# A change to a kernel

A Trainium2 kernel in raw Bass. Each change is traced through the code before it is run; then its result is given, and at the end why.

## The inputs

From the reference program:

~~~python
D_MODEL = 1024
BATCH = 1
SEQ = 256
DEPTH = 2
ATTN_HEADS = 16
HEAD_DIM = 64
ATTN_WIDTH = ATTN_HEADS * HEAD_DIM
IDX_HEADS = 8
IDX_DIM = 64
IDX_SCALE = (IDX_HEADS ** -0.5) * (IDX_DIM ** -0.5)
TOPK_MAX = 256
Q_BLOCK = 128
ROPE_THETA = 10000.0
D_INNER = 2 * D_MODEL
SSM_HEAD_DIM = 64
SSM_HEADS = D_INNER // SSM_HEAD_DIM
SSM_GROUPS = 4
HEADS_PER_GROUP = SSM_HEADS // SSM_GROUPS
D_STATE = 128
SSM_CONV = 4
SSM_CHUNK = 256
XBC_WIDTH = D_INNER + 2 * SSM_GROUPS * D_STATE
D_FF = 2816
FFN_CONV = 3
EPS = 1e-6
SPLITS = (ATTN_WIDTH, ATTN_WIDTH, ATTN_WIDTH, IDX_HEADS * IDX_DIM, IDX_DIM, IDX_HEADS,
          D_INNER, XBC_WIDTH, SSM_HEADS, D_MODEL, D_MODEL)
IN_WIDTH = sum(SPLITS)
SPLIT_POINTS = tuple(int(v) for v in np.cumsum(SPLITS)[:-1])
MLA_HEADS = 8
MLA_NOPE = 64
MLA_ROPE = 32
MLA_QK = MLA_NOPE + MLA_ROPE
MLA_V = 64
MLA_Q_RANK = 384
MLA_KV_RANK = 256
ROPE_BASE = 10000.0
GLA_HEADS = 4
GLA_DK = 64
GLA_DV = 128
GLA_GATE_RANK = 16
GLA_TAU = 16.0
def setup_inputs(seed=0):
    out = dict(first_inputs(seed))
    for name, value in second_inputs(seed + 1).items():
        if name != "x":
            out[name + "_2"] = value
    return out
def setup_inputs(seed=0):
    import zlib
    import numpy as np
    out = dict(_drawn_inputs(seed))
    spreads = {}
    factors = {'q_norm_g': 6.884,
     'k_norm_g': 6.712,
     'ssm_conv_b': 8.0,
     'd_skip': 3.078,
     'ffn_conv_b': 8.0,
     'norm1_g_2': 3.066,
     'mla_q_norm_g_2': 8.0,
     'mla_kv_norm_g_2': 8.0,
     'mla_q_head_g_2': 8.0,
     'mla_k_head_g_2': 8.0,
     'gla_b_gate_2': 3.114,
     'gla_out_g_2': 6.472,
     's5_lam_re_2': 64.0,
     's5_lam_im_2': 24.192,
     's5_b_re_2': 33.864,
     's5_b_im_2': 34.128,
     's5_c_re_2': 34.016,
     's5_c_im_2': 34.672,
     's5_log_dt_2': 25.488,
     's5_b_glu_2': 62.724,
     'gate_b_2': 8.0,
     'norm2_g_2': 4.225}
    for name, (base, spread) in spreads.items():
        noise = np.random.default_rng([zlib.crc32(name.encode()), seed]).standard_normal(out[name].shape)
        drawn = base * np.exp(spread * noise) if base else spread * noise
        out[name] = __import__('jax').numpy.asarray(drawn.astype(out[name].dtype))
    for name, factor in factors.items():
        out[name] = (out[name] * factor).astype(out[name].dtype)
    return out
~~~

## The kernel

This version passes the check below. Parts that the changes do not touch are left out, as marked.

~~~python
from contextlib import ExitStack
import numpy as np
import concourse.bass as bass
from concourse import mybir
F32 = mybir.dt.float32
F32R = mybir.dt.float32r
I32 = mybir.dt.int32
ACT = mybir.ActivationFunctionType
ALU = mybir.AluOpType
T = 256
NEG = -1e30
GONE = -3e38
# ... lines 13 to 137 left out
def stage_c(l):
# ... lines 139 to 151 left out
    uv = [native_group("v2", l, j, "mla_w_ukv_2", 2, [[(128 * (4 * j + h) + 64, 64) for h in range(4)]], "ckv",
                       "native tokens") for j in range(2)]
    g = [groups_of("g%d" % i, l, w, 8, 2736 + 1024 * i, 8, "h") for i in range(3)]
    b = [groups_of("b%d" % i, l, "w_br_%s_2" % nm, 4, 0, 8, src)
         for i, (nm, src) in enumerate((("mla", "mla"), ("gla", "gla"), ("s5", "glu")))]
# ... lines 157 to 162 left out
STAGES = [(stage_a, 0), (stage_b, 0), (stage_a, 1), (stage_b, 1), (stage_c, 0), (stage_d, 0), (stage_c, 1),
          (stage_d, 1)]
class Plan:
    def __init__(self):
# ... lines 167 to 169 left out
        for st, (build, l) in enumerate(STAGES):
            self.base.append(len(self.units))
            first = len(self.groups)
            for g in build(l):
                g.stage = st
                banks = (0, 1, 2, 3, 6, 7) if build in (stage_b, stage_d) else (0, 1)
                g.bank = banks[(len(self.groups) - first) % len(banks)]
                g.before = prev.get(g.bank)
                prev[g.bank] = g
                for x in g.units:
                    x.group, x.stage, x.i = g, st, len(self.units)
                    x.offset = offset
                    offset += 128 * x.nk * x.n
                    x.split = not (isinstance(x.mode, str) and x.mode.startswith("native"))
                    x.half = None
                    if x.split:
                        x.half = nsplit % NHALF
                        x.half_before = by_half.get(x.half)
                        by_half[x.half] = x.i
                        nsplit += 1
                    self.units.append(x)
                g.units[0].first = g.units[-1].last = True
                g.end = g.units[-1].i
                self.groups.append(g)
        self.base.append(len(self.units))
        self.opens = set(self.base[:8]) | {g.units[0].i for g in self.groups
                                           if g.kind == "res" and g.gi == 0 and g.stage in (0, 2, 4, 6)}
        self.words = offset
        self.ended = {g.end: g for g in self.groups}
        for st in range(8):
            [g for g in self.groups if g.stage == st][-1].closing = True
        self.closing = [[g for g in self.groups if g.stage == st][-1] for st in range(8)]
        for x in self.units:
# ... lines 203 to 209 stand in the diff
    def inc(self, *key, by=1):
        self.n += by
        if key:
            assert self.counted == (key in self.at) and (not self.counted or self.at[key] == self.n), key
            self.at[key] = self.n
        return self.sem
    def __call__(self, *key):
        return (self.sem, self.at[key]) if self.counted else (self.sem, 1)
    def now(self):
        return self.sem, self.n
class Count:
    def then_inc(self, *a):
        return self
    def nothing(self, *a, **k):
        return self
    wait_ge = matmul = transpose = activation = tensor_tensor = tensor_scalar = scalar_tensor_tensor = nothing
    tensor_copy = tensor_tensor_reduce = tensor_tensor_scan = max = match_replace = reciprocal = memset = nothing
    dma_start = add_instruction = nothing
class Prog:
    def __init__(self, eng):
        self.eng, self.seen = eng, {}
    def wait_ge(self, *events):
        for sem, value in events:
            if self.seen.get(sem.name, 0) < value:
                self.eng.wait_ge(sem, value)
                self.seen[sem.name] = value
class Lane:
    def __init__(self, sig, name, banks, scratch):
        self.b, self.s = banks, scratch
        self.P, self.A, self.V, self.G = (sig(f"{name}_{e}") for e in ("tensor", "scalar", "vector", "gpsimd"))
def turn_ticks(first, n, num, den):
    return [first + (num * i) // den for i in range(n)]
A_TICKS = {
    "dt": [7, 8],
    "attn0": [5, 7, 9, 11, 13, 15, 17, 19, 21, 23, 25, 27, 29, 31, 33, 35, 39, 41, 43, 45, 47, 51, 53, 55, 57, 59, 61,
              63, 65, 67, 69, 71],
    "attn1": [5, 7, 9, 11, 13, 15, 18, 20, 22, 24, 31, 33, 35, 37, 39, 41, 43, 45, 47, 49, 51, 55, 57, 59, 61, 63, 65,
              67, 69, 71, 73, 75],
    "ssd": [9, 11, 13] + [17, 19, 21, 23, 25, 27] + [29, 31, 33, 35, 37, 39] + [45, 47, 49, 51, 53, 55]
           + [57, 59, 61, 63, 65, 67] + [69],
    "gate0": [76, 78, 80], "gate1": [80, 82, 84], "gate2": [84, 86, 88], "gate3": [88, 90, 92],
# ... lines 251 to 262 stand in the diff
S5_TICKS = {stage_b: [5, 10, 15, 20, 24, 28, 32, 36] + turn_ticks(46, 25, 17, 25),
            stage_d: [3, 6, 10, 14, 18, 22, 26, 30] + turn_ticks(34, 25, 26, 25)}
def program(nc, io):
    plan = Plan()
    units = plan.units
    ctx = ExitStack()
    with ctx:
        def sb(name, shape, dt=F32):
            return ctx.enter_context(nc.sbuf_tensor(name, shape, dt))
        def sem(name):
            return ctx.enter_context(nc.semaphore(name))
        sigs = []
        def sig(name):
            sigs.append(Sig(sem(name)))
            return sigs[-1]
        COL, NCOL = vec_columns()
        CON, NCON = const_columns()
        XT = sb("XT", [128, 8, T])
        WH = sb("WH", [128, NHALF, SLOT], F32R)
        WL = sb("WL", [128, NHALF, SLOT], F32R)
        cst = sb("cst", [128, NCON])
        cols = sb("cols", [128, NCOL + 30])
        rows = sb("rows", [128, 128])
        trig = sb("trig", [128, 2, T])
        mod = sb("mod", [128, 2, 48])
        nsc = sb("nsc", [128, 16])
        small_at = int(nc.sbuf_base)
        small = sb("small", [128, 1200])
        csr = nc.alloc_sbuf_tensor_at("csr", [128, T], F32R, offset=small_at + 4 * 400)
        picks = sb("picks", [128, 32], F32R)
# ... lines 293 to 302 left out
        scr = sb("scr", [128, 9, 512])
        bank = [ctx.enter_context(nc.psum_tensor(f"bank{i}", [128, 512], F32)) for i in range(8)]
        def con(name, a=0, b=None, rows_=128):
            o, k = CON[name]
            return cst[0:rows_, o + a:o + (k if b is None else b)]
# ... lines 308 to 317 left out
        def v2(ap, n=2):
            return ap.rearrange("p (a b) -> p a b", a=n)
# ... lines 320 to 328 left out
        GA, GM, MS = ar(oGA, 8, T), ar(oGM, 8, T), ar(oMS, 512)
# ... lines 330 to 333 left out
        for nm, n in (("QH", 2048), ("KH", 2048), ("VV", 1024), ("OA", 1024), ("CQ", 768), ("CKV", 512), ("GQ", 512),
                      ("GK", 512), ("BC", 512), ("GV", 1024), ("GR", 1024), ("EB", 512), ("KT", 512), ("KET", 512),
                      ("AT", 1024), ("SF", 1536), ("SU", 1024), ("free", 256), ("C0", 512), ("CS", 2048),
# ... lines 337 to 346 left out
        SU, U = ar(a2["SU"], 4, T), ar(a2["U"], 16, 64)
# ... lines 348 to 354 left out
        trig_flat = trig[:, :, :].rearrange("p a b -> p (a b)")
# ... lines 356 to 366 left out
        LA, LB = Lane(sig, "lane_a", bank[2:4], [scr[:, 0, :], scr[:, 1, :]]), Lane(
            sig, "lane_b", bank[4:6], [scr[:, 2, :], scr[:, 3, :]])
        LC = Lane(sig, "lane_c", bank[6:8], [scr[:, 4, :], scr[:, 5, :], scr[:, 6, :]])
# ... lines 370 to 375 left out
        unit_done = sig("unit_done")
        hi_done, lo_vector, lo_gpsimd = sig("hi_done"), sig("lo_vector"), sig("lo_gpsimd")
        ev_scalar, ev_vector = sig("bank_scalar"), sig("bank_vector")
# ... lines 379 to 382 left out
        def bank_free(g):
            engines = [ev_vector, ev_scalar] if g.kind == "pe" else [ev_vector if g.kind in FREED_BY_VECTOR else ev_scalar]
            return [s(*g.key, g.stage) for s in engines]
# ... lines 386 to 400 left out
        for st, (build, l) in enumerate(STAGES):
            for table, of in ((A_TICKS, stage_a), (C_TICKS, stage_c)):
                if build is of:
# ... lines 404 to 406 left out
        for l in range(2):
            st = 3 + 2 * l
            for s in S5_TICKS[STAGES[st][0]]:
# ... lines 410 to 418 left out
        def sync_program(e):
# ... lines 420 to 429 left out
            dst = io["out"].rearrange("p (a b) -> p a b", b=T)
            for gi in range(4):
                p.wait_ge(ev_vector("res", 1, gi, 7))
                e.dma_start(dst[:, 2 * gi:2 * gi + 2, :], XT[:, 2 * gi:2 * gi + 2, :]).then_inc(
                    out_done.inc("out", gi, by=16), 16)
            p.wait_ge(out_done("out", 3))
        def tensor_program(e):
# ... lines 437 to 496 left out
            def pair_pe(L, l, pr, before, bi, q, k, v, v_ready):
                p.wait_ge(L.V("k", l, bi))
                if before is not None:
# ... lines 500 to 523 left out
            def steps(l):
                p.wait_ge(ev_scalar("dt", l, 0, 2 * l))
                for t in range(2):
                    ins = e.transpose(LC.b[0][:, 64 * t:64 * t + 40], scr[0:40, 4, 128 * t:128 * t + 128],
# ... lines 528 to 593 left out
            def gla(l):
# ... lines 595 to 661 left out
            def heads(l, par):
                L = (LB, LA)[par]
                m = 4 + l
                p.wait_ge(LC.A("y5", l, 0))
# ... lines 666 to 671 left out
                for pr, before in ((par, None), (par + 2, par)):
                    yield from pair_pe(L, m, pr, before, par + 2, lambda h: QH[:, h, :], lambda h: KH[:, h, :],
                                       lambda h, t: VV2[:, t, 64 * h:64 * h + 64],
                                       ev_scalar("v2", l, 1, 4 + 2 * l))
# ... lines 676 to 680 left out
            def s5(l):
# ... lines 682 to 694 left out
                def kernel_(ts):
                    for t in ts:
                        ins = mm(LB.b[1][:, 32 * t:32 * t + 32],
                                 [(PADB[i][:, t, :], C0[:, i, t, :].unsqueeze(1).to_broadcast([128, 2, 16]))
                                  for i in range(2)])
                    ins.then_inc(L.P.inc(*(("kernel", l) if ts[-1] == 15 else ())), 1)
                def y(h, b, ns):
                    xr, xi = (v2(x, 8) for x in S5_TILES[h][1:3])
                    for n in ns:
                        t = 8 * h + n
                        mm(b[:, 64 * n:64 * n + 64], [(TM[:, t, :], U[:, t, :])], start=(n == 0), stop=False)
                        ins = mm(b[:, 64 * n + 1:64 * n + 64], [(PADC[0][:, t, :], xr[:, n, 0:63]),
                                                               (PADC[1][:, t, :], xi[:, n, 0:63])],
                                 start=False, stop=(n == 7))
                    ins.then_inc(L.P.inc(*(("y5", l, h) if ns[-1] == 7 else ())), 1)
                yield
                yield
                p.wait_ge(L.A("pad", l, 0))
                turned(0, 0)
                turned(0, 1)
                yield
                p.wait_ge(L.A("pad", l, 1), L.A("bt", l, 0, 0))
                turned(1, 0)
                p.wait_ge(L.A("bt", l, 0, 1))
                turned(1, 1)
                yield
                p.wait_ge(L.V("c0", l))
                kernel_(range(0, 4))
                yield
                p.wait_ge(L.A("bt", l, 1, 0), L.V("u", l, 1))
                inputs(0, range(0, 4))
                yield
                inputs(0, range(4, 8))
                yield
                kernel_(range(4, 8))
# ... lines 730 to 741 stand in the diff
                p.wait_ge(L.V("states", l, 0), L.A("tm", l), L.A("cw", l, 0), L.A("cw", l, 1), L.V("km", l))
                for n in range(4):
                    y(0, LB.b[1], range(2 * n, 2 * n + 2))
                    yield
                p.wait_ge(L.V("turned", l, 1), L.V("states", l, 1))
                for n in range(4):
                    y(1, L.b[0], range(2 * n, 2 * n + 2))
                    yield
                for i in range(7):
                    yield
            def empty(n):
                for i in range(n):
                    yield
            SOURCE = {"h": (HTH, HTL), "m": (HTH, HTL), "m2": (HTH, HTL), "o": (OTH, OTL), "y": (XCH, XCL),
                      "f1": FFP[0], "f2": FFP[1], "mla": (BRH[0], BRL[0]), "gla": (BRH[1], BRL[1]),
                      "s5": (BRH[2], BRL[2]), "glu": (GOH, GOL)}
            def chunk_ready(x, k):
                l = x.group.l
                if x.src == "h":
                    return h_ready(x.stage, k)
                if x.src == "m":
                    return ev_vector("mixlo", l, k // 2)
                if x.src == "m2":
                    return ev_vector("mergelo", l, k // 2)
                if x.src == "o":
                    return LA.V("olo", l, k // 2)
                if x.src == "y":
                    return (LA, LB)[k // 4 % 2].V("ylo", l, k // 4, k // 2 % 2)
                if x.src == "f1":
                    return ev_vector("fflo", l, k)
# ... lines 772 to 775 left out
                if x.src == "gla":
# ... lines 777 to 825 left out
            def opening(xs):
# ... lines 827 to 831 left out
                for k in range(8):
                    p.wait_ge(chunk_ready(xs[0], k))
                    for x in xs:
# ... lines 835 to 837 left out
                        alone = x is xs[2]
# ... lines 839 to 844 left out
            make = {"attn0": lambda l: attn(l, LA, 0), "attn1": lambda l: attn(l, LB, 1), "ssd": ssd, "dt": steps,
                    "gate0": lambda l: gate(l, 0), "gate1": lambda l: gate(l, 1), "gate2": lambda l: gate(l, 2),
                    "gate3": lambda l: gate(l, 3), "cuto": lambda l: empty(2), "gla": gla, "norms": norms,
                    "heads0": lambda l: heads(l, 0), "heads1": lambda l: heads(l, 1), "cutm": lambda l: empty(1),
                    "key": key, "s5": s5, "s5set": lambda l: empty(33)}
            live = {}
            for u in range(len(units) + 1):
                g = plan.ended.get(u - 3)
                if g and g.kind == "res" and g.gi == 2 and g.stage < 7:
                    p.wait_ge(norm_vector("sq", g.stage + 1, 2))
                    sums(5, square_sum, g.stage + 1, start=True)
# ... lines 856 to 868 left out
        S5_TILES = [(scr[:, 4, :], scr[:, 5, :], scr[:, 6, :], trig_flat),
                    (scr[:, 4, :], trig_flat, scr[:, 8, :], scr[:, 7, :])]
        def square_tile(c):
            return scr[:, 5 + c // 2 % 2, T * (c % 2):T * (c % 2) + T]
        square_sum = scr[:, 8, 0:T]
        def urgent(g):
            return (g.kind in ("so", "b2") and g.gi == 3) or g.kind == "glu"
        def residual_ready(st, c):
            l = STAGES[st - 1][1]
            return ev_vector("res", l, c // 2, st - 1) if c % 2 else ev_vector("half", l, c // 2, st - 1)
        def norm_tile(c):
            return scr[:, c // 2, T * (c % 2):T * (c % 2) + T]
        rstd = scr[:, 7, 0:T]
        def scalar_program(e):
            p = Prog(e)
            table = [None, 0]
            def act(out, a, func, bias=None, scale=None, accum=None):
                need = act_set(func)
                if need is not None and need != table[0]:
# ... lines 888 to 891 left out
                if func is None:
                    return None
                kw = {}
                if bias is not None:
                    kw["bias"] = bias
                if scale is not None:
                    kw["scale"] = scale
                if accum is not None:
                    kw["accum_out"] = accum
                return e.activation(out, a, func, **kw)
            def hi(x):
                p.wait_ge(weights_in[x.i % NSLOT](x.i))
                if x.half_before is not None:
                    p.wait_ge(unit_done(x.half_before))
                act(half(WH, x), raw(x), ACT.Copy).then_inc(hi_done.inc(x.i), 1)
            def rsqrt(out, src, n, S, *key, rows_=128):
                act(out, src, ACT.Ln, scale=1.0 / n, bias=con("eps", rows_=rows_)).then_inc(S.inc(), 1)
                p.wait_ge(S.now())
                act(out, out, ACT.Exp, scale=-0.5).then_inc(S.inc(*key), 1)
            def boundary(st):
                l, ab = STAGES[st][1], st < 4
# ... lines 913 to 932 left out
            def evac(g, s):
                k, l, gi = g.key
                ps, st = bank[g.bank], g.stage
                plain = {"iq": (IQ, "pair"), "q": (Q, "pair"), "k": (K, "pair"), "su": (SU, "pair"), "gq": (GQ, "pair"),
                         "gk": (GK, "pair"), "ckv": (CKV, "pair"), "v": (VV, "tokens"), "gv": (GV, "tokens"),
                         "v2": (VV2, "tokens")}
                if s == 0:
                    p.wait_ge(unit_done(g.end))
                if s == 0 and k in plain:
                    dst, how = plain[k]
                    if how == "pair":
                        ins = act(dst[:, 2 * gi:2 * gi + 2, :], v2(ps[:, :]), ACT.Copy)
                    else:
                        ins = act(dst[:, :, 256 * gi:256 * gi + 256], v2(ps[:, :]), ACT.Copy)
                    ins.then_inc(ev_scalar.inc(k, l, gi, st), 1)
                elif s == 0 and k == "dt":
                    act(scr[0:40, 4, 0:T], ps[0:40, 0:T], ACT.Copy).then_inc(ev_scalar.inc(k, l, gi, st), 1)
# ... lines 950 to 960 left out
                elif s == 0 and k in ("ga", "gm"):
                    dst = (GA if k == "ga" else GM)[:, 2 * gi:2 * gi + 2, :]
                    act(dst, v2(ps[:, :]), ACT.Tanh, scale=0.5).then_inc(ev_scalar.inc(k, l, gi, st), 1)
                elif s == 0 and k == "z":
                    if gi >= 2:
                        p.wait_ge(ev_vector("z", l, gi - 2))
                    act(scr[:, 7 + gi % 2, :], ps[:, :], ACT.Silu).then_inc(ev_scalar.inc(k, l, gi, st), 1)
# ... lines 968 to 971 left out
                elif s == 1 and k == "res" and gi < 3 and st < 7:
# ... lines 973 to 975 left out
                    act(scr[:, 5 + gi % 2, :], flat(XT[:, 2 * gi:2 * gi + 2, :]), ACT.Square).then_inc(
                        norm_scalar.inc("sq", st + 1, 2 * gi + 1), 1)
                elif k == "up":
                    t = scr[:, gi % 5, :]
# ... lines 980 to 992 left out
                elif s == 0 and k == "cq":
                    if gi == 0:
                        ins = act(CQ[:, 0:2, :], v2(ps[:, :]), ACT.Copy)
# ... lines 996 to 1000 left out
                elif s == 0 and k == "gr":
                    act(GR[:, 2 * gi:2 * gi + 2, :], v2(ps[:, :]), ACT.Silu).then_inc(ev_scalar.inc(k, l, gi, st), 1)
# ... lines 1003 to 1027 left out
                elif k == "glu":
                    if s == 0:
                        for h in range(2):
                            c = 2 * gi + h
                            ins = act(scr[:, 7 + gi, h * T:h * T + T], ps[:, h * T:h * T + T], ACT.Tanh, scale=0.5,
# ... lines 1033 to 1039 left out
                elif s == 0 and k == "ff":
                    if gi >= 5:
                        p.wait_ge(ev_vector("ff2lo", l, gi - 5))
                    act(scr[:, gi % 5, :], ps[:, :], ACT.Relu).then_inc(ev_scalar.inc(k, l, gi, st), 1)
                elif s == 1 and k == "ff":
                    p.wait_ge(ev_vector("ff", l, gi, st))
                    act(FFP[1][0][:, 2 * gi:2 * gi + 2, :], v2(scr[:, gi % 5, :]), ACT.Copy).then_inc(
                        ev_scalar.inc("ff2hi", l, gi), 1)
            def rope_act(L, m, bi, xq, xk, n, width, ready):
# ... lines 1049 to 1056 left out
                p.wait_ge(L.A.now())
# ... lines 1058 to 1101 left out
            def ssd(l):
# ... lines 1103 to 1106 left out
                p.wait_ge(L.A.now())
# ... lines 1108 to 1115 left out
                for g in range(4):
                    yield
                    yield
                    for j in range(4):
# ... lines 1120 to 1129 left out
                        p.wait_ge(L.A.now())
# ... lines 1131 to 1160 left out
            def gla(l):
# ... lines 1162 to 1166 left out
                p.wait_ge(L.A.now())
                act(L.s[1], L.s[0], ACT.Abs).then_inc(L.A.inc(), 1)
                p.wait_ge(L.A.now())
                act(L.s[1], L.s[1], ACT.Exp, scale=-1.0).then_inc(L.A.inc(), 1)
                p.wait_ge(L.A.now())
# ... lines 1172 to 1183 left out
                for h in range(5):
                    if h < 4:
# ... lines 1186 to 1190 left out
                        p.wait_ge(L.A.now())
# ... lines 1192 to 1215 left out
            def heads(l, par):
                L, m, st = (LB, LA)[par], 4 + l, 4 + 2 * l
                for bi in (par, par + 2):
# ... lines 1219 to 1227 left out
                    p.wait_ge(L.A.now())
# ... lines 1229 to 1233 left out
            def cutm(l):
# ... lines 1235 to 1256 left out
            def s5(l):
                L = LC
                def spread(dst, src, *key):
                    for hf in range(2):
                        R = slice(64 * hf, 64 * hf + 64)
                        ins = act(dst[R].rearrange("p t (i o) -> p (t i) o", o=32)[:, :, 16 * hf:16 * hf + 16],
                                  src[R].rearrange("p t (i o) -> p (t i) o", o=16), ACT.Copy)
                    ins.then_inc(L.A.inc(*key), 1)
                def channels(comp, h):
                    b = (LC.b, LA.b)[h]
                    p.wait_ge(L.P("turned", l, comp, h))
                    for n in range(2):
                        ins = act(BT[comp][:, 8 * h + 4 * n:8 * h + 4 * n + 4, :], v2(b[n][:, :], 4), ACT.Copy)
# ... lines 1270 to 1275 left out
                def out(h, r, b):
                    p.wait_ge(L.P("y5", l, h))
                    for j in range(4):
                        dst = SU[32 * r:32 * r + 32, :, :].rearrange("p c (k j) -> p c k j", j=4)[:, :, :, j]
                        ins = act(dst, v2(b[32 * j:32 * j + 32, 256 * (r % 2):256 * (r % 2) + 256], 4), ACT.Copy)
                    ins.then_inc(L.A.inc(*(("y5", l, h) if r % 2 else ())), 1)
# ... lines 1282 to 1288 left out
                yield
                p.wait_ge(L.A.now())
                channels(0, 0)
                channels(0, 1)
                yield
                channels(1, 0)
                channels(1, 1)
                yield
                for i in range(8):
                    yield
                pairs = [(i, j) for i in range(4) for j in range(i, 4)]
                p.wait_ge(L.V("km", l))
                shifts(pairs[0:4])
                yield
                shifts(pairs[4:7])
                yield
                shifts(pairs[7:10])
                yield
                p.wait_ge(L.P("kernel", l), L.V("cw", l))
                spread(PADC[1], CS[:, 1], "cw", l, 1)
                yield
                p.wait_ge(L.G("padc", l))
                spread(PADC[0], CS[:, 0], "cw", l, 0)
                yield
                yield
                yield
                yield
                out(0, 0, LB.b[1])
                yield
                out(0, 1, LB.b[1])
# ... lines 1319 to 1327 stand in the diff
                yield
                tanh(1)
                yield
                yield
                p.wait_ge(L.V("ys", l, 1))
                for j in range(2):
                    c = slice(2 * j, 2 * j + 2)
                    act(BRH[2][:, c, :], SU[:, c, :], ACT.Copy, scale=0.5).then_inc(L.A.inc("yshi", l, j), 1)
                yield
                yield
            def steps(l):
                yield
                yield
            def key(l):
                yield
                yield
            make = {"attn0": lambda l: attn(l, LA, 0), "attn1": lambda l: attn(l, LB, 1), "ssd": ssd, "dt": steps,
                    "gate0": lambda l: gate(l, 0), "gate1": lambda l: gate(l, 1), "gate2": lambda l: gate(l, 2),
                    "gate3": lambda l: gate(l, 3), "cuto": cuto, "gla": gla, "norms": norms,
                    "heads0": lambda l: heads(l, 0), "heads1": lambda l: heads(l, 1), "cutm": cutm, "s5": s5,
                    "key": key, "s5set": s5set}
            e.dma_start(cols[:, 0:NCOL], io["cols"]).then_inc(in_cols.inc("in", by=16), 16)
            e.dma_start(posi, io["pos"].partition_broadcast(128)).then_inc(in_pos.inc("in", by=16), 16)
            e.dma_start(silc, io["crow"].partition_broadcast(128)).then_inc(in_c.inc("in", by=16), 16)
            for j in range(1, 16, 2):
                e.dma_start(ar(1024 * j, 1024), io["wada"][0, j]).then_inc(ada_first[j].inc("in", by=16), 16)
            e.dma_start(rows[:, :], io["rows"].partition_broadcast(128)).then_inc(in_rows.inc("in", by=16), 16)
            p.wait_ge(in_c("in"))
            act(silc, silc, ACT.Silu).then_inc(start_scalar.inc("c"), 1)
            x, y = scr[:, 4, 0:T], scr[:, 4, T:512]
# ... lines 1358 to 1387 left out
        def vector_program(e):
            p = Prog(e)
            def serial(ins, S, *key):
                ins.then_inc(S.inc(*key), 1)
                p.wait_ge(S.now())
# ... lines 1393 to 1396 left out
            def residual(g, l):
                st, ps = g.stage, bank[g.bank]
# ... lines 1399 to 1413 left out
            def boundary(st):
                if st:
                    residual(plan.closing[st - 1], STAGES[st - 1][1])
                if st == 8:
                    return
                l = STAGES[st][1]
# ... lines 1420 to 1448 left out
            def conv(name, ntap, l, cs, outs, ps, ready, g):
                nch = 24 if name == "ssm_conv" else 44
                at = list(ready)
                for d in range(1, ntap):
                    for h in range(2):
# ... lines 1454 to 1457 left out
                        if d == ntap - 1 and h:
                            ins.then_inc(ev_vector.inc(*g.key, g.stage), 1)
                        else:
                            ins.then_inc(ev_vector.inc(), 1)
                        at[h] = ev_vector.now()
            def evac(g, s):
                k, l, gi = g.key
                ps, st = bank[g.bank], g.stage
# ... lines 1466 to 1472 left out
                elif s == 0 and k == "z":
                    p.wait_ge(ev_scalar(k, l, gi, st), LC.V("y", l, 2 * gi + 1))
                    x = flat(XC[:, c2, :])
                    e.tensor_tensor(x, x, scr[:, 7 + gi % 2, :], ALU.mult).then_inc(ev_vector.inc("z", l, gi), 1)
                elif s == 0 and k == "ao":
                    p.wait_ge(ev_scalar("ga", l, gi, st))
                    d = GA[:, c2, :]
                    e.scalar_tensor_tensor(d, d, 1.0, v2(ps[:, :]), ALU.add, ALU.mult).then_inc(
                        ev_vector.inc(k, l, gi, st), 1)
                elif s == 0 and k == "so":
                    p.wait_ge(ev_scalar("gm", l, gi, st))
                    d, a = GM[:, c2, :], GA[:, c2, :]
                    serial(e.scalar_tensor_tensor(d, d, 1.0, v2(ps[:, :]), ALU.add, ALU.mult), ev_vector, k, l, gi, st)
# ... lines 1486 to 1492 left out
                elif s == 1 and k == "res" and st < 7:
                    p.wait_ge(norm_scalar("sq", st + 1, 2 * gi + 1))
                    t = scr[:, 5 + gi % 2, :]
# ... lines 1496 to 1502 left out
                elif k == "up":
                    t = scr[:, gi % 5, :]
# ... lines 1505 to 1520 left out
                elif s == 0 and k == "b1":
                    p.wait_ge(ev_scalar("g1", l, gi, st), LA.V("og", l, 3))
                    e.scalar_tensor_tensor(MG[:, c2, :], GX[:, c2, :], 1.0, v2(ps[:, :]), ALU.add, ALU.mult).then_inc(
                        ev_vector.inc(k, l, gi, st), 1)
                elif s == 0 and k in ("b0", "b2"):
                    d, m = (GX if k == "b0" else G2)[:, c2, :], MG[:, c2, :]
                    p.wait_ge(ev_scalar("g" + k[1], l, gi, st))
                    serial(e.scalar_tensor_tensor(d, d, 1.0, v2(ps[:, :]), ALU.add, ALU.mult), ev_vector, k, l, gi, st)
# ... lines 1529 to 1534 left out
                elif k == "glu":
                    if s == 0:
                        p.wait_ge(ev_scalar(k, l, gi, st), LC.V("ys", l, 1))
                        e.scalar_tensor_tensor(GO[:, c2, :], v2(scr[:, 7 + gi, :]), 1.0, SU[:, c2, :], ALU.add,
# ... lines 1539 to 1543 left out
                elif k == "ff":
                    t = scr[:, gi % 5, :]
# ... lines 1546 to 1548 left out
                    elif s == 1:
                        p.wait_ge(ev_scalar("ff2hi", l, gi))
                        e.tensor_tensor(FFP[1][1][:, c2, :], v2(t), FFP[1][0][:, c2, :].bitcast(F32),
                                        ALU.subtract).then_inc(ev_vector.inc("ff2lo", l, gi), 1)
            def rope_dve(L, m, bi, xq, xk, gq, gk, cosap, sinap, n):
# ... lines 1554 to 1560 left out
                for i, x in enumerate((xq, xk)):
                    e.tensor_tensor(v2(s[i]), v2(b[i]), twice(sinap), ALU.mult).then_inc(L.V.inc(), 1)
                    e.tensor_tensor(v2(x), v2(x), twice(cosap), ALU.mult).then_inc(L.V.inc(), 1)
                p.wait_ge(L.V.now())
# ... lines 1565 to 1567 left out
            def pair_dve(L, m, pr, before, mask, scale, si, ready):
                mx, nb, sm, rc = (small[:, si + 4 * i:si + 4 * i + 4] for i in range(4))
                p.wait_ge(L.P("qk", m, pr), *ready)
                if before is not None:
# ... lines 1572 to 1577 left out
                p.wait_ge(L.V.now())
# ... lines 1579 to 1591 left out
            def turn(L, x, cosap, sinap, key, l):
# ... lines 1593 to 1595 left out
                e.tensor_tensor(v2(s, n), v2(b, n), sinap.unsqueeze(1).to_broadcast([128, n, T]), ALU.mult).then_inc(
                    L.V.inc(key + "s", l), 1)
                e.tensor_tensor(v2(x, n), v2(x, n), cosap.unsqueeze(1).to_broadcast([128, n, T]), ALU.mult).then_inc(
                    L.V.inc(), 1)
                p.wait_ge(L.V.now())
# ... lines 1601 to 1649 left out
            def ssd(l):
# ... lines 1651 to 1664 left out
                e.tensor_tensor(adt2.rearrange("p (t n h) -> p t n h", t=2, n=2),
                                v2(dt).unsqueeze(2).to_broadcast(four),
# ... lines 1667 to 1735 left out
            def gla(l):
# ... lines 1737 to 1756 left out
                e.tensor_copy(KET, v2(L.b[1][:, :])).then_inc(L.V.inc("kendt", l), 1)
# ... lines 1758 to 1778 left out
                p.wait_ge(L.V.now())
# ... lines 1780 to 1784 left out
                p.wait_ge(L.V.now())
# ... lines 1786 to 1788 left out
                        ins = e.tensor_copy(SF[R, n, :, :].rearrange("p (i q) e -> p i q e", q=2)[:, :, par, :],
                                            S[n][R, :].rearrange("p (i e) -> p i e", e=128))
                ins.then_inc(L.V.inc("sf", l), 1)
                yield
                for h in range(5):
                    if h:
                        i = h - 1
                        p.wait_ge(L.A("ors", l, i), ev_scalar("gr", l, i // 2, st))
                        serial(e.scalar_tensor_tensor(OG[:, i, :], OG[:, i, :], col("gla_out_g_2", l),
                                                      L.s[i % 2][:, 0:T], ALU.mult, ALU.mult), L.V)
                        e.tensor_tensor(OG[:, i, :], OG[:, i, :], GR[:, i, :], ALU.mult).then_inc(
                            L.V.inc("og", l, i), 1)
                    yield
                for j in range(2):
                    c = slice(2 * j, 2 * j + 2)
                    p.wait_ge(L.A("oghi", l, j))
                    e.tensor_tensor(BRL[1][:, c, :], OG[:, c, :], BRH[1][:, c, :].bitcast(F32),
                                    ALU.subtract).then_inc(L.V.inc("oglo", l, j), 1)
                yield
            def norms(l):
                L = LB
                for X, n, key, g in ((CQ, 3, "cq", "mla_q_norm_g_2"), (CKV, 2, "ckv", "mla_kv_norm_g_2")):
                    yield
                    p.wait_ge(L.A(key + "rs", l))
                    for c in range(n):
                        ins = e.scalar_tensor_tensor(X[:, c, :], X[:, c, :], col(g, l, c), L.s[0][:, 0:T], ALU.mult,
                                                     ALU.mult)
                    ins.then_inc(L.V.inc(key, l), 1)
                    yield
            def heads(l, par):
                L, m = (LB, LA)[par], 4 + l
                for bi in (par, par + 2):
                    xq, xk = ar(a2["QH"] + 512 * bi, 512), ar(a2["KH"] + 512 * bi, 512)
                    p.wait_ge(ev_scalar("pe", l, 0, 4 + 2 * l))
                    e.tensor_copy(v2(L.s[1][64:96, :]), twice(PE2)).then_inc(L.V.inc("pe2", m, bi), 1)
                    yield
                    p.wait_ge(L.A("sq", m, bi))
                    e.scalar_tensor_tensor(v2(xq), v2(xq), col("mla_q_head_g_2", l), twice(con("rot")), ALU.mult,
                                           ALU.mult).then_inc(L.V.inc("turned", m, bi), 1)
                    p.wait_ge(L.A("rs", m, bi, 1), LB.G("pe", l))
                    e.scalar_tensor_tensor(xk, xk, col("mla_k_head_g_2", l), L.s[1], ALU.mult, ALU.mult).then_inc(
                        L.V.inc(), 1)
                    p.wait_ge(L.A("rs", m, bi, 0), L.V("turned", m, bi))
                    e.tensor_tensor(xq, xq, L.s[0], ALU.mult).then_inc(L.V.inc("k", m, bi), 1)
                    yield
                for pr, before in ((par, None), (par + 2, par)):
                    yield from pair_dve(L, m, pr, before,
                                        lambda t: con("mask", 128, 256) if t == 0 else con("mask"),
                                        96 ** -0.5, 16 * par, [L.V("k", m, par + 2)])
            def cutm(l):
                for j in range(2):
                    c = slice(2 * j, 2 * j + 2)
                    p.wait_ge(LB.A("oahi", l, j))
                    e.tensor_tensor(BRL[0][:, c, :], OA[:, c, :], BRH[0][:, c, :].bitcast(F32),
                                    ALU.subtract).then_inc(LB.V.inc("oalo", l, j), 1)
                yield
            def reduce_angle(x, t, S, *key):
                magic = 12582912.0
                serial(e.tensor_scalar(t, x, float(1 / (2 * np.pi)), magic, ALU.mult, ALU.add), S)
                serial(e.tensor_scalar(t, t, magic, None, ALU.subtract), S)
                for c in (TWO_PI_A, TWO_PI_B, TWO_PI_C):
                    serial(e.scalar_tensor_tensor(x, t, -c, x, ALU.mult, ALU.add), S)
                e.tensor_scalar(x, x, float(np.float32(3.1415925)), float(np.float32(-3.1415925)), ALU.min,
                                ALU.max).then_inc(S.inc(*key), 1)
            def s5set(l):
                L = LC
                V = L.V
# ... lines 1856 to 1891 left out
                w0, w1, w2, w3 = (scr[:, i // 2, 256 * (i % 2):256 * (i % 2) + 256].rearrange(
# ... lines 1893 to 1929 left out
                for n in (1, 2, 4, 8, 16, 32):
                    m0, m1 = (scr[:, 2 + i, 0:16 * n].rearrange("p (a b) -> p a b", b=n) for i in range(2))
                    cb, sb_ = (t.unsqueeze(2).to_broadcast([128, 16, n]) for t in (cs, sn))
                    fa, fb = fr[:, :, 0:n], fi[:, :, 0:n]
                    ga, gb = fr[:, :, n:2 * n], fi[:, :, n:2 * n]
                    e.tensor_tensor(m0, fb, sb_, ALU.mult).then_inc(V.inc(), 1)
                    e.tensor_tensor(m1, fb, cb, ALU.mult).then_inc(V.inc(), 1)
                    if n == 32:
                        yield
                    e.tensor_tensor(ga, fa, cb, ALU.mult).then_inc(V.inc(), 1)
                    serial(e.tensor_tensor(gb, fa, sb_, ALU.mult), V)
                    if n > 8:
                        yield
                    e.tensor_tensor(ga, ga, m0, ALU.subtract).then_inc(V.inc(), 1)
                    serial(e.tensor_tensor(gb, gb, m1, ALU.add), V)
                    if n < 32:
                        if n < 16:
                            yield
                        doubled()
                    yield
            def s5(l):
                L = LC
                V, r4, dd = L.V, s5c(12), s5c(13)
                g_re, g_im = L.b[0][:, :], L.b[1][:, :]
                def steps(r):
                    p.wait_ge(ev_scalar("su", l, 0, 4 + 2 * l), ev_scalar("su", l, 1, 4 + 2 * l), L.G("bs", l))
                    src = SU[32 * r:32 * r + 32, :, :].rearrange("p c (k i) -> p c k i", i=4)
                    for i in range(4):
                        ins = e.tensor_copy(U[32 * i:32 * i + 32, 4 * r:4 * r + 4, :], src[:, :, :, i])
                    ins.then_inc(V.inc("u", l, r), 1)
                def kernel_():
                    p.wait_ge(L.P("kernel", l), V("c0", l))
                    for r in range(4):
                        ins = e.tensor_copy(dd[96:128, 4 * r:4 * r + 4], col("s5_d_2", l, 0, 4)[32 * r:32 * r + 32, :])
# ... lines 1964 to 1970 stand in the diff
                def table(i, h):
                    return ar(a2["TAB"] + 1024 * i + 512 * h, 512)
                def back_turn(h):
                    a0, a1, a2_, a3 = S5_TILES[h]
                    p.wait_ge(L.P("in", l, h))
                    e.tensor_tensor(a0, g_re, table(0, h), ALU.mult).then_inc(V.inc(), 1)
                    serial(e.tensor_tensor(a1, g_im, table(1, h), ALU.mult), V)
                    e.tensor_tensor(a0, a0, a1, ALU.add).then_inc(V.inc(), 1)
                    e.tensor_tensor(a2_, g_re, table(1, h), ALU.mult).then_inc(V.inc(), 1)
                    p.wait_ge(V.now())
                    serial(e.tensor_tensor(a1, g_im, table(0, h), ALU.mult), V)
                    e.tensor_tensor(a1, a1, a2_, ALU.subtract).then_inc(V.inc("turned", l, h), 1)
                def scans(h):
                    a0, a1, a2_, a3 = S5_TILES[h]
                    for out, src in ((a2_, a0), (a0, a1)):
                        p.wait_ge(V.now())
                        for n in range(8):
                            t = 8 * h + n
                            ins = e.tensor_tensor_scan(v2(out, 8)[:, n, :], r4[:, t:t + 1].to_broadcast([128, 64]),
                                                       v2(src, 8)[:, n, :], 0.0, ALU.mult, ALU.add)
                        ins.then_inc(V.inc(), 1)
                def turn(h):
                    a0, a1, a2_, a3 = S5_TILES[h]
                    p.wait_ge(V.now())
                    e.tensor_tensor(a1, a2_, table(0, h), ALU.mult).then_inc(V.inc(), 1)
                    serial(e.tensor_tensor(a3, a0, table(1, h), ALU.mult), V)
                    e.tensor_tensor(a1, a1, a3, ALU.subtract).then_inc(V.inc(), 1)
# ... lines 1998 to 2006 stand in the diff
                def gated(cp):
                    Y = flat(SU[:, 2 * cp:2 * cp + 2, :])
                    p.wait_ge(L.A("tanh", l, cp))
                    e.scalar_tensor_tensor(Y, L.s[cp], 1.0, Y, ALU.add, ALU.mult).then_inc(V.inc("ys", l, cp), 1)
                yield
                yield
                yield
                steps(0)
                steps(1)
                yield
                steps(2)
                steps(3)
                yield
                yield
                back_turn(0)
                yield
# ... lines 2023 to 2032 stand in the diff
                yield
                scans(1)
                yield
# ... lines 2036 to 2043 stand in the diff
                yield
                gated(0)
                yield
                gated(1)
                yield
                yield
                for j in range(2):
                    c = slice(2 * j, 2 * j + 2)
                    p.wait_ge(L.A("yshi", l, j))
                    e.scalar_tensor_tensor(BRL[2][:, c, :], SU[:, c, :], 0.5, BRH[2][:, c, :].bitcast(F32), ALU.mult,
                                           ALU.subtract).then_inc(V.inc("yslo", l, j), 1)
                yield
            def steps(l):
                yield
                src = v2(LC.b[0][:, 0:128])
                p.wait_ge(LC.P("dt", l), in_rows("in"))
                e.tensor_copy(v2(small[:, 64:80]), src[:, :, 0:8])
                e.tensor_tensor(v2(dt), src[:, :, 8:40], twice(rows[:, 32 * l:32 * l + 32]), ALU.add).then_inc(
                    ev_vector.inc("dt", l, 0, 2 * l), 1)
                yield
            def key(l):
                yield
                p.wait_ge(LB.P("key", l), LC.P("y5", l, 1))
                e.tensor_copy(KH[64:128, 0, :], LB.b[0][64:128, 0:T]).then_inc(LB.V.inc("key", l), 1)
                yield
            def ada(l, j, tile, ready):
                p.wait_ge(ready, start_scalar("c"))
                e.tensor_tensor_reduce(tile, tile, silc, 1.0, 0.0, ALU.mult, ALU.add, mod[:, l, j:j + 1]).then_inc(
                    ada_vec.inc("sum", l, j), 1)
                part = {15: 0, 23: 1, 47: 2}.get(j)
                if part is not None:
                    a, b = ((0, 16), (16, 24), (24, 48))[part]
                    p.wait_ge(in_cols("in"), ada_vec.now())
# ... lines 2077 to 2083 left out
            make = {"attn0": lambda l: attn(l, LA, 0), "attn1": lambda l: attn(l, LB, 1), "ssd": ssd, "dt": steps,
                    "gate0": lambda l: gate(l, 0), "gate1": lambda l: gate(l, 1), "gate2": lambda l: gate(l, 2),
                    "gate3": lambda l: gate(l, 3), "cuto": cuto, "gla": gla, "norms": norms,
                    "heads0": lambda l: heads(l, 0), "heads1": lambda l: heads(l, 1), "cutm": cutm, "s5": s5,
# ... lines 2088 to 2090 left out
            x, y = scr[:, 4, 0:T], scr[:, 5, 0:T]
# ... lines 2092 to 2096 left out
            y = scr[:, 4, T:512]
# ... lines 2098 to 2126 left out
        def gpsimd_program(e):
            p = Prog(e)
            S = LC.G
            def powers(l, i):
                p.wait_ge(LC.V("lam", l), S.now())
# ... lines 2132 to 2137 left out
                p.wait_ge(S.now())
# ... lines 2139 to 2184 left out
        posi = scr[:, 8, 0:T].bitcast(I32)
# ... lines 2186 to 2255 left out
def declare(nc):
# ... lines 2257 to 2259 left out
    io = {k: nc.dram_tensor("in_" + k, s, I32 if k == "pos" else F32, kind="ExternalInput").ap()
          for k, s in shapes.items()}
    io["out"] = nc.dram_tensor("out_0", [128, 2048], F32, kind="ExternalOutput").ap()
# ... lines 2263 to 2273 left out
~~~

## The check

Each version is built for the chip and then run in the instruction-level simulator with its race detector on. The run must end, and the outputs must be finite and agree with the reference within bounds. A version can fail by a data race, a semaphore race, a deadlock, NaN or inf, wrong values, a read of memory that it has not written, or a refusal by the build. The simulator fills memory that was never written with NaN and refuses most reads of bytes that still belong to an earlier tile.

## Change 1, to the kernel above

~~~diff
--- before.py
+++ after.py
@@ -203,7 +203,7 @@
             b = self.base[x.stage + 1] - self.base[x.stage]
             u = x.i - self.base[x.stage]
             x.pool = x.split and (STAGES[x.stage][0] is stage_b and u < 44 and x.i % 4 == 3
-                                  or STAGES[x.stage][0] is stage_c and 15 <= u < 45 and u % 3 == 0)
+                                  or STAGES[x.stage][0] is stage_c and 15 <= u < 27 and u % 3 == 0)
 class Sig:
     def __init__(self, sem):
         self.sem, self.at, self.n, self.counted = sem, {}, 0, False
@@ -251,12 +251,12 @@
     "cuto": [81, 83],
 }
 C_TICKS = {
-    "gla": [12, 16, 17, 18, 19, 21, 22, 23, 24, 25, 26, 27],
+    "gla": [12, 16, 17, 19, 20, 22, 23, 24, 25, 26, 27, 28],
     "norms": [8, 9, 10, 11],
     "key": [25, 27],
-    "heads0": [30, 31, 34, 35, 38, 40, 42, 43, 46, 48, 50, 51],
-    "heads1": [32, 33, 36, 37, 39, 41, 43, 44, 47, 49, 51, 52],
-    "cutm": [55],
+    "heads0": [30, 32, 34, 36, 39, 41, 44, 46, 48, 50, 53, 55],
+    "heads1": [31, 33, 35, 37, 40, 42, 45, 47, 49, 51, 54, 56],
+    "cutm": [58],
     "s5": [1, 2, 3, 5, 6, 7, 8, 9, 10, 11, 12, 13, 14, 15, 16, 17, 18, 19, 20, 21, 22, 23, 24, 25, 26, 27, 30, 32, 34,
            36, 38, 40],
 }
@@ -730,12 +730,12 @@
                 yield
                 kernel_(range(8, 12))
                 yield
+                kernel_(range(12, 16))
+                yield
                 p.wait_ge(L.V("turned", l, 0), L.A("bt", l, 1, 1), L.V("u", l, 3))
                 inputs(1, range(0, 4))
                 yield
                 inputs(1, range(4, 8))
-                yield
-                kernel_(range(12, 16))
                 yield
                 for i in range(5):
                     yield
@@ -1319,9 +1319,7 @@
                 yield
                 yield
                 yield
-                out(1, 2, L.b[0])
-                yield
-                out(1, 3, L.b[0])
+                yield
                 yield
                 yield
                 tanh(0)
@@ -1964,7 +1962,7 @@
                     ins.then_inc(V.inc(), 1)
                     serial(e.tensor_tensor(KM[:, :, :], v2(LB.b[1][:, :], 16),
                                            con("same").unsqueeze(1).to_broadcast([128, 16, 32]), ALU.mult), V)
-                    own = v2(scr[96:128, 4, :], 16)
+                    own = v2(trig_flat[96:128, :], 16)
                     serial(e.tensor_tensor(own, con("id")[96:128, 96:128].unsqueeze(1).to_broadcast([32, 16, 32]),
                                            dd[96:128, :].unsqueeze(2).to_broadcast([32, 16, 32]), ALU.mult), V)
                     serial(e.tensor_tensor(KM[96:128], KM[96:128], own, ALU.add), V, "km", l)
@@ -1998,9 +1996,15 @@
                     e.tensor_tensor(a2_, a2_, table(1, h), ALU.mult).then_inc(V.inc(), 1)
                     serial(e.tensor_tensor(a0, a0, table(0, h), ALU.mult), V)
                     serial(e.tensor_tensor(a2_, a2_, a0, ALU.add), V, "states", l, h)
+                def out(r):
+                    p.wait_ge(L.P("y5", l, 1))
+                    for j in range(4):
+                        dst = SU[32 * r:32 * r + 32, :, :].rearrange("p c (k j) -> p c k j", j=4)[:, :, :, j]
+                        ins = e.tensor_copy(dst, v2(L.b[0][32 * j:32 * j + 32, 256 * (r % 2):256 * (r % 2) + 256], 4))
+                    ins.then_inc(V.inc("y5", l, r), 1)
                 def gelu(cp):
                     Y, t = flat(SU[:, 2 * cp:2 * cp + 2, :]), L.s[cp]
-                    p.wait_ge(L.A("y5", l, 0), L.A("y5", l, 1))
+                    p.wait_ge(L.A("y5", l, 0), V("y5", l, 3))
                     serial(e.tensor_tensor(t, Y, Y, ALU.mult), V)
                     serial(e.tensor_scalar(t, t, 0.044715, 1.0, ALU.mult, ALU.add), V)
                     e.tensor_tensor(t, t, Y, ALU.mult).then_inc(V.inc("gelu", l, cp), 1)
@@ -2023,10 +2027,10 @@
                 yield
                 scans(0)
                 yield
+                kernel_()
                 yield
                 turn(0)
                 yield
-                kernel_()
                 yield
                 back_turn(1)
                 yield
@@ -2036,8 +2040,13 @@
                 yield
                 turn(1)
                 yield
-                for i in range(9):
-                    yield
+                for i in range(6):
+                    yield
+                out(2)
+                yield
+                out(3)
+                yield
+                yield
                 gelu(0)
                 yield
                 gelu(1)
~~~

### Trace

1. Hunks in order.
- `x.pool`: in stage_c the GpSimd share of the split units shrinks from `u < 45` to `u < 27`; touches `lo_vector`, `lo_gpsimd`.
- `C_TICKS`: "gla", "heads0", "heads1" and "cutm" are retimed; "s5" and "key" stay.
- TensorE `s5`: `kernel_(range(12, 16))` moves ahead of `inputs(1, ...)`; bank `LB.b[1]` (bank 5), `L.P("kernel", l)`.
- ScalarE `s5`: `out(1, 2, L.b[0])` and `out(1, 3, L.b[0])` are removed; the key `L.A("y5", l, 1)` goes.
- VectorE `kernel_`: `own` moves from `scr[96:128, 4, :]` to `trig_flat[96:128, :]`.
- VectorE: a new `out(r)` reads `L.b[0]` (bank 6), writes `SU`, key `V("y5", l, r)`; `gelu` waits on `V("y5", l, 3)`.
- VectorE schedule: `kernel_()` moves between `scans(0)` and `turn(0)`; `out(2)` and `out(3)` are added.

2. Step counts. ScalarE had three yields, two outs with one yield between, two yields: that is 3+1+2 = 6, and now 3+1+2 = 6. VectorE had 1+9 yields after `turn(1)`, now 1+6+1+1+1 = 10. The `kernel_` move keeps its yields. TensorE keeps its count. The tick lists keep 12, 12, 12 and 1 entries.

3. Keys. Is `L.A("y5", l, 1)` still waited on? The printed uses are `gelu` (changed) and `heads` on TensorE, which waits `LC.A("y5", l, 0)`. `key` waits `LC.P("y5", l, 1)`, still incremented. No printed wait names the removed key.

4. Placement of the steps, as index and tick. TensorE: index 5 (tick 8) `inputs(0, 0..3)`, 6 `inputs(0, 4..7)`, 7 and 8 `kernel_`, 9 (tick 12) `kernel_(12..15)`, 10 and 11 `inputs(1)` (ticks 13, 14), five empty steps, `y(0)` at 17 to 20 (ticks 20 to 23), `y(1)` at 21 to 24 (ticks 24 to 27). VectorE: `back_turn(0)` at index 6 (tick 9), `scans(0)` 8 (tick 11), `kernel_()` 9 (tick 12), `turn(0)` 10 (tick 13). The printed context gives `back_turn(0)`, `yield`, then one more `yield` at line 2023; `back_turn(1)` falls at 12, `scans(1)` at 14, `turn(1)` at 16, `out(2)` at 23 (tick 26), `out(3)` at 24 (tick 27), `gelu(0)` at 26 (tick 30).

5. Deadlock at `kernel_()`? VectorE at tick 12 waits `L.P("kernel", l)`, given by TensorE at tick 12 with no new wait in front. `inputs(1)` at tick 13 waits `L.V("turned", l, 0)` from tick 9. Both waits point backward or level.

6. Deadlock at `out(2)`? VectorE at tick 26 waits `L.P("y5", l, 1)`, which TensorE gives only in `y(1, L.b[0], range(6, 8))` at tick 27. TensorE must therefore pass ticks 26 and 27 without needing VectorE work that sits behind `out(2)`. Other lanes live there: "gla" indices 9 and 10 at ticks 26 and 27, "key" at 25 and 27. With "gla" ahead of "s5" in the table, VectorE's "gla" step of tick 26 probably precedes `out(2)`, and TensorE's "gla" step of tick 27 could need only steps of tick 26 or earlier. VectorE also produces the `lo_vector` half of weight units, and units with u = 27 and beyond now go to VectorE; how far ahead of the unit that split is issued stands in left-out lines, as do the TensorE body of `gla` and the tick loop. The old ScalarE `out(1, 2)` stood at a later index: `channels` at 3 and 4 by the TensorE waits is not printed, so its tick cannot be fixed. This stays open as a possible stall, not shown.

7. The new `own` in `trig_flat[96:128, :]`. `S5_TILES[0] = (scr4, scr5, scr6, trig_flat)`. After `scans(0)`, `a2_` (scr6) and `a0` (scr4) hold the scan results, so scr4 is live and `own` had to leave it. `a3 = trig_flat` is not live until `turn(0)` writes it. `own` is written by the `serial(tensor_tensor(own, ...))` and read by the `serial` KM add, which ends with `p.wait_ge(S.now())`; `turn(0)` opens with `p.wait_ge(V.now())`. That wait closes the write-after-read on `a3`. Shape: 512 floats viewed as [32, 16, 32], and both inputs of the add start at partition 96.

8. Earlier users of `trig`. The first s5 write to `trig_flat` was `turn(0)`; it is now one step earlier. Who reads `trig` in stage c before it? `heads` waits `LB.G("pe", l)`, which points to GpSimd work on the shared key, and VectorE uses `con("rot")` in `xq`. Whether GpSimd reads `trig` as cos and sin is left out (lines 2139 to 2184). `PE2` is copied to partitions 64:96, while `own` covers 96:128 only. The `kernel_` write is preceded by `L.P("kernel", l)` and the scans, nearly the same chain that preceded `turn(0)`. In the previous layer `trig_flat` is `xr` of `y(1)` on TensorE, ordered through `L.P("y5", l, 1)`, which VectorE now waits on itself. Nothing printed shows an unordered access.

9. Bank 5 and bank 6. VectorE reads `LB.b[1]` after `L.P("kernel", l)`; `y(0, LB.b[1])` waits `L.V("km", l)`. `inputs(1)` writes banks 6 and 7 after `L.V("turned", l, 0)`, separate from bank 5. The new `out` reads bank 6 after `L.P("y5", l, 1)`, attached to the last matmul; the Trainium skill's page "TensorE: Matmul & The Clock Gate" states that matmuls finish in program order. ScalarE no longer reads bank 6 there, so no two-engine read of the bank arises.

10. Legality of `out`. One PSUM input, fp32, 32 partitions from quadrant j into quadrant r; start partitions 0, 32, 64, 96. Source `v2(..., 4)` is [32, 4, 64], destination [32, 4, 64]. It has a single input, so the two-input start-partition rule does not apply.

11. `SU` hazards. `out(2)` writes rows 64:96, `out(3)` rows 96:128, with disjoint `j` columns; ScalarE writes rows 0:64. Earlier reads of `SU` are VectorE `steps(r)`, followed by many `V.now()` waits. `gelu` waits `V("y5", l, 3)`, whose count includes `V("y5", l, 2)`, and `L.A("y5", l, 0)`. Those two waits cover all four quadrants.

12. Waits lost with the ScalarE outs. ScalarE no longer waits `L.P("y5", l, 1)` directly. Its next step `tanh(0)` depends on VectorE `gelu` by its key (body left out), which follows `out(3)`. A later TensorE writer of bank 6 or a ScalarE writer over scr7/scr8 relied on a chain: `glu` evacuation writes `scr[:, 7 + gi]` after `tanh`, so after `gelu`, so after `y(1)`. The `key` copy into `KH` waits `LC.P("y5", l, 1)` itself. Later bank 6 writes in stage_d follow units that consume `yslo`, issued after `out`.

13. Weighing. No printed line shows a certain fault. The riskiest new access is the `own` write into `trig_flat`, closed toward `turn(0)` by `p.wait_ge(V.now())`; next is the tick-26 wait in `out(2)` on a tick-27 TensorE step, a possible deadlock resting on left-out lines, then a race from the retimed lanes. The forecast is a pass, with moderate confidence.

Verdict before the run: it passes the check (chance of passing: 60 in 100).

### Result

The version failed with a data race.

~~~text
RaceCondition: Single-core race (core 0)
WRITE(scr) without proper synchronization with prior op READ(scr) which is DVE instruction #2093, but this WRITE is only synchronized with DVE instructions through #2092.
Prior Instruction I-22908 : DVE TensorScalarPtr wait:S[lane_a_scalar]>=110 out=[dt.float32@arena_set+2560:[[24064, 128], [1, 512]]] in=[dt.float32@arena_set+2560:[[24064, 128], [1, 512]], dt.float32@cols_set+408:[[1040, 128], [1, 1]], dt.float32@scr_set+512:[[4608, 128], [1, 512]]] op0=AluOpType.mult reverse0=False op1=AluOpType.mult reverse1=False apply_transpose=False is_tensor_scalar_addr=False is_scalar_tensor_tensor=True is_tensor_tensor_scan=False negate_second_output=False  update:S[lane_a_vector]++1
Current Instruction I-22920 : DVE TensorCopy wait:S[unit_done]>=407 out=[dt.float32@scr_set+295424:[[4608, 32], [1, 512]]] in=[dt.float32@arena_set+16128:[[24064, 32], [0, 2], [1, 256]]]  update:S[lane_a_vector]++1
~~~

## Trying a fix

The prior instruction reads scr+512, which is LA.s[1]: in VectorE heads(l, 1) it scales xk by mla_k_head_g_2. Arena offset 2560 fits 2048 + 512, so likely bi = 1. The current instruction writes 295424 = 64 * 4608 + 512, the pe2 copy into LA.s[1][64:96] of bi = 3. It needs DVE #2093; the order reaches only #2092, likely the turned write that the xq product waits on. The copy itself waits only on ev_scalar("pe", ...). The "heads1" ticks of these two steps moved from 33 and 36 to 33 and 35; a wait issued between them likely covered the read before. The repair must order the copy after the lane's VectorE work. L.V.now() does so in the loop for both lanes; heads0 has the same slip.

~~~diff
--- before.py
+++ after.py
@@ -1819,4 +1819,5 @@
                     xq, xk = ar(a2["QH"] + 512 * bi, 512), ar(a2["KH"] + 512 * bi, 512)
                     p.wait_ge(ev_scalar("pe", l, 0, 4 + 2 * l))
+                    p.wait_ge(L.V.now())
                     e.tensor_copy(v2(L.s[1][64:96, :]), twice(PE2)).then_inc(L.V.inc("pe2", m, bi), 1)
                     yield
~~~

The wait takes the lane's current VectorE count, which includes the xk read and the xq product after it, so the copy cannot start before either has finished. It names only increments of instructions already issued on the same engine, so it adds no deadlock and leaves every count unchanged. What remains is a second fault hidden behind this one: another access of the retimed lanes in left-out lines, or the wait in out(2). A pass is more likely than not. Chance of passing: 70 in 100.

The patched version passed the check.

The pass confirms that the missing order was the fault, for this build; the patched version was not run on a chip. The message reports the race in lane_a alone. The try's "heads0 has the same slip" holds only for the lane's own code: there the read at tick 32 and the rewrite at 34 have between them the wait of "heads1" at tick 33 on its own `L.V("turned", m, bi)`, which likely covers the read. The try also said that the copy waits only on `ev_scalar("pe", ...)`; in the message it carries a wait for `unit_done`, which `heads` does not name and which did not cover the read. The added wait orders more than the reported race needs: the copy also waits for the `xq` product, and on the first trip for any earlier unfinished VectorE work of the lane. That an earlier wait had covered the read was a guess. Whether "heads0" needs the wait was not tested.

## Why change 1 failed

The message points to the rule: on VectorE a rewrite must follow a wait or an explicit drain that covers the earlier read, even though both are on one engine. Before the change "heads0" at tick 35 waited on its own `L.V("turned", m, bi)`, issued after the read, which likely covered it; that step now runs at 36. The tick loop and the other VectorE work between these ticks are left out, so this rests on the printed steps alone.

Harm on a chip is unclear (not run). The Trainium skill's page "VectorE: DVE Perf Modes" measures a stale read-after-write, which one intervening instruction removes; here the hazard is a write after a read, and the `xq` multiply lies between.

The trace in hindsight. Step 2 says of the retiming only "The tick lists keep 12, 12, 12 and 1 entries", which is true but does not show that the accesses stay ordered under the new interleaving. No step ran `heads`; step 13 only mentions "a race from the retimed lanes", ranked last. Its "No printed line shows a certain fault" missed a printed rewrite that no wait of its own lane guarded. Listing ticks 33 to 36, old against new, shows the likely covering wait gone.

Step 4 misread the "s5" list, which skips 4: index n from 3 to 25 is tick n + 2. Index 5 is tick 7, `kernel_()` tick 11, `y(1)` ticks 23 to 26, `out(2)` tick 25. Steps 5, 6 and 13 inherit the error of one; tick 30 for `gelu(0)` is right. Step 6 also said that the tick of the old ScalarE `out(1, 2)` cannot be fixed; counting back from the end of the 32 steps puts it at index 24, tick 26. The stall of step 6 did not occur: the patched version keeps `out(2)` at tick 25, and its run ended.

To carry over. When a change retimes interleaved lanes in raw Bass, take each scratch buffer that one engine accesses twice, at least once to write, and find the wait that covers the first access before the second. If it is not in the lane's own code, list the steps between the two ticks, old and new, to see whether a neighbour's wait still falls there.
